# A change to a kernel

A Trainium2 kernel in Tile. Each change is traced through the code before it is run; then its result is given, and at the end why.

## The inputs

From the reference program:

~~~python
D_MODEL = 1024
BATCH = 1
SEQ = 256
DEPTH = 1
CHUNK = 64
Q_BLOCK = 2 * CHUNK
HEAD_DIM = 64
CONV_CH = 256
CONV_W = 3
SB_HEADS = 6
FOX_HEADS = 6
SB_DIM = SB_HEADS * HEAD_DIM
FOX_DIM = FOX_HEADS * HEAD_DIM
D_MIX = CONV_CH + SB_DIM + FOX_DIM
D_IN = 3 * CONV_CH + 3 * SB_DIM + 3 * FOX_DIM + FOX_HEADS
N_MOD = 6
N_EXPERTS = 32
TOP_K = 4
D_EXPERT = D_MODEL
SWIGLU_ALPHA = 1.702
SWIGLU_LIMIT = 7.0
EPS = 1e-6
kernel_name = 'hybrid_conv_stickbreak_fox_moe_adaln'
_drawn_inputs = setup_inputs
def setup_inputs(seed: int = 0) -> dict:
    key = jax.random.key(seed)
    ks = jax.random.split(key, 24)
    nrm = jax.random.normal
    f32 = jnp.float32
    L, D, E = DEPTH, D_MODEL, N_EXPERTS
    return {
        'x': nrm(ks[0], (BATCH, SEQ, D), f32),
        'c': nrm(ks[1], (BATCH, D), f32),
        'norm1_g': 1.0 + 0.05 * nrm(ks[2], (L, D), f32),
        'w_ada': 0.5 * D ** -0.5 * nrm(ks[3], (L, D, N_MOD * D), f32),
        'b_ada': 0.02 * nrm(ks[4], (L, N_MOD * D), f32),
        'w_in': D ** -0.5 * nrm(ks[5], (L, D, D_IN), f32),
        'conv_w': CONV_W ** -0.5 * nrm(ks[6], (L, CONV_W, CONV_CH), f32),
        'sb_q_g': 1.0 + 0.05 * nrm(ks[7], (L, HEAD_DIM), f32),
        'sb_k_g': 1.0 + 0.05 * nrm(ks[8], (L, HEAD_DIM), f32),
        'fox_q_g': 1.0 + 0.05 * nrm(ks[9], (L, HEAD_DIM), f32),
        'fox_k_g': 1.0 + 0.05 * nrm(ks[10], (L, HEAD_DIM), f32),
        'fox_f_b': 2.0 + 0.5 * nrm(ks[11], (L, FOX_HEADS), f32),
        'out_norm_g': 1.0 + 0.05 * nrm(ks[12], (L, D_MIX), f32),
        'w_out': D_MIX ** -0.5 * nrm(ks[13], (L, D_MIX, D), f32),
        'norm2_g': 1.0 + 0.05 * nrm(ks[14], (L, D), f32),
        'router_w': D ** -0.5 * nrm(ks[15], (L, D, E), f32),
        'router_b': 0.01 * nrm(ks[16], (L, E), f32),
        'w_mlp1': D ** -0.5 * nrm(ks[17], (L, E, D, 2 * D_EXPERT), f32),
        'b_mlp1': 0.01 * nrm(ks[18], (L, E, 2 * D_EXPERT), f32),
        'w_mlp2': D_EXPERT ** -0.5 * nrm(ks[19], (L, E, D_EXPERT, D), f32),
        'b_mlp2': 0.01 * nrm(ks[20], (L, E, D), f32),
    }
def setup_inputs(seed=0):
    import zlib
    import numpy as np
    out = dict(_drawn_inputs(seed))
    spreads = {}
    factors = {'sb_q_g': 5.896,
     'sb_k_g': 6.644,
     'fox_q_g': 6.262,
     'fox_k_g': 5.046,
     'router_b': 3.484,
     'b_mlp1': 28.214,
     'b_mlp2': 34.867}
    for name, (base, spread) in spreads.items():
        noise = np.random.default_rng([zlib.crc32(name.encode()), seed]).standard_normal(out[name].shape)
        drawn = base * np.exp(spread * noise) if base else spread * noise
        out[name] = __import__('jax').numpy.asarray(drawn.astype(out[name].dtype))
    for name, factor in factors.items():
        out[name] = (out[name] * factor).astype(out[name].dtype)
    return out
~~~

## The kernel

This version passes the check below.

~~~python
import itertools
from contextlib import ExitStack, contextmanager, nullcontext
import concourse.bass as bass
import concourse.tile as tile
from concourse import mybir
from concourse.masks import make_identity
from concourse._compat import with_exitstack
F32 = mybir.dt.float32
F32R = mybir.dt.float32r
BF16 = mybir.dt.bfloat16
I32 = mybir.dt.int32
U32 = mybir.dt.uint32
AF = mybir.ActivationFunctionType
ALU = mybir.AluOpType
AX = mybir.AxisListType
PSUM = bass.MemoryType.PSUM
P = 128
D = 1024
KD = D // P
S = 256
NT = S // P
NE = 32
TOPK = 4
HD = 64
EPS = 1e-6
BIG = -1.0e30
CH = 2048
KINDS = {"l": 7, "h": 8, "x": 2, "c": 3}
RING = "llllccchhhhhhxhhlllx"
CAP = 64
MORE = ((64, 32), (96, 64), (160, 64), (224, 32))
C_C, C_N1, C_N2, C_ON, C_CW, C_G = 0, 8, 16, 24, 32, 38
C_FB, C_RB, C_BC = 42, 48, 80
NP1 = 128
def bcast(ap, n):
    return ap.rearrange("p (a o) -> p a o", o=1).to_broadcast([ap.shape[0], ap.shape[1], n])
@with_exitstack
def trunk(ctx: ExitStack, tc: tile.TileContext, x_d, p1_d, p2_d, be_d, ada_d, win_d, wout_d, w1_d, w2_d, out_d):
    nc = tc.nc
    const = ctx.enter_context(tc.tile_pool(name="const", bufs=1))
    ring = ctx.enter_context(tc.tile_pool(name="ring", bufs=2))
    tmp = ctx.enter_context(tc.tile_pool(name="tmp", bufs=2))
    sm = ctx.enter_context(tc.tile_pool(name="sm", bufs=2))
    psA = ctx.enter_context(tc.tile_pool(name="psA", bufs=2, space=PSUM))
    psB = ctx.enter_context(tc.tile_pool(name="psB", bufs=2, space=PSUM))
    def big(kind, name):
        return ring.tile([P, CH], F32, tag=kind, bufs=KINDS[kind], name=name)
    def t2k(name, dtype=F32):
        return tmp.tile([P, 512], dtype, tag="t2", name=name)
    def t4o(name):
        return tmp.tile([P, 1024], F32, tag="o", bufs=1, name=name)
    def t1k(name, tag="aT"):
        return sm.tile([P, 256], F32, tag=tag, name=name)
    def pa(name):
        return psA.tile([P, 2, 512], F32, tag="A", name=name)
    def pj(name):
        return psB.tile([P, 512], F32, tag="J", name=name)
    def pb(name):
        return psB.tile([P, 512], F32, tag="B", name=name)
    last = []
    def mm(out, lhsT, rhs, start, stop):
        last[:] = [nc.tensor.matmul(out, lhsT, rhs, start=start, stop=stop, skip_group_check=True).ins]
    def turn(out, in_):
        last[:] = [nc.tensor.transpose(out, in_, ident).ins]
    def queue(*stages):
        for stage in stages:
            with tc.issue_after(last[0]) if last else nullcontext():
                stage()
    def mm3(out, lhsT, rhs, start, stop):
        for i, j in ((0, 0), (0, 1), (1, 0)):
            mm(out, lhsT[i].bitcast(F32R), rhs[j].bitcast(F32R), start and i + j == 0, stop and i == 1)
    def load(src, name, p=P, kind="l"):
        t = big(kind, name)[0:p, 0:src.shape[1]]
        nc.sync.dma_start(t, src)
        return t
    def split(t, name):
        hi, lo = big("h", f"{name}h"), big("h", f"{name}l")
        for i in range(2):
            cs = slice(i * CH // 2, (i + 1) * CH // 2)
            nc.scalar.copy(hi[:, cs].bitcast(F32R), t[:, cs])
            nc.vector.tensor_tensor(lo[:, cs].bitcast(F32R), t[:, cs], hi[:, cs], op=ALU.subtract)
        return hi, lo
    def view(pair, pattern, **kw):
        return tuple(t.rearrange(pattern, **kw) for t in pair)
    nc.scalar.preload_act_table_set("natural_log_exp_and_others")
    p1 = sm.tile([P, NP1], F32, tag="ox", name="p1")
    nc.scalar.dma_start(p1, p1_d)
    xr = const.tile([P, NT, D], F32, name="xr")
    nc.sync.dma_start(xr, x_d.rearrange("(t p) d -> p t d", p=P))
    fw, rw = t1k("fw"), t1k("rw")
    ident = const.tile([P, P], F32, name="ident")
    make_identity(nc, ident)
    one = const.tile([P, 1], F32, name="one")
    nc.vector.memset(one, 1.0)
    masks = big("c", "masks").rearrange("p (n c) -> p n c", c=P)
    nones, LT, NGE, zero, BD = (masks[:, i, :] for i in range(5))
    ONGT = masks[:, 5:7, :]
    NSB = masks[:, 7:10, :]
    NFX = masks[:, 10:13, :]
    ones = ONGT[:, 0, :]
    nc.vector.memset(ones, 1.0)
    nc.vector.memset(nones, -1.0)
    nc.vector.memset(zero, 0.0)
    def keep(out, src, fill, sign, op):
        nc.gpsimd.affine_select(out=out, in_=src, compare_op=op, fill=fill, base=0,
                                pattern=[[-sign, P]], channel_multiplier=sign)
    LE = sm.tile([P, P], F32, tag="ox", name="LE")
    keep(LE, ones, 0.0, -1, ALU.is_ge)
    keep(LT, ones, 0.0, -1, ALU.is_gt)
    keep(NGE, nones, 0.0, 1, ALU.is_ge)
    keep(ONGT[:, 1, :], ones, 0.0, 1, ALU.is_gt)
    GT = ONGT[:, 1, :]
    for t, sign, op in ((NSB, -1, ALU.is_gt), (NFX, 1, ALU.is_ge)):
        nc.vector.memset(t[:, 1, :], 0.0)
        for b in (0, 2):
            keep(t[:, b, :], zero, BIG, sign, op)
    nc.vector.memset(BD, 0.0)
    nc.vector.memset(BD[0:64, 0:64], 1.0)
    nc.vector.memset(BD[64:128, 64:128], 1.0)
    SELE = const.tile([P, NE], F32, name="SELE")
    for j in range(4):
        r = slice(32 * j, 32 * j + 32)
        nc.vector.tensor_copy(SELE[r, :], ident[r, r])
    SEL6 = SELE[:, 0:6]
    slots = const.tile([P, CAP + 32], F32, name="slots")
    iote = const.tile([P, NE], F32, name="iote")
    for t, base in ((slots, 1), (iote, 0)):
        n = t.shape[1]
        ints = t2k(f"iota{base}", I32)[:, 0:n]
        nc.gpsimd.iota(ints, pattern=[[1, n]], base=base, channel_multiplier=0)
        nc.vector.tensor_copy(t, ints)
    epsc = const.tile([P, 1], F32, name="epsc")
    nc.vector.memset(epsc, EPS)
    def rsqrt_mean(out, in_, n):
        nc.scalar.activation(out, in_, AF.Ln, scale=1.0 / n, bias=epsc)
        nc.scalar.activation(out, out, AF.Exp, scale=-0.5)
    hT2 = tuple(big("c", f"hT{i}").rearrange("p (k s) -> p k s", k=KD) for i in "hl")
    xn = big("x", "xn").rearrange("p (t d) -> p t d", t=NT)
    hT = big("x", "hT").rearrange("p (k s) -> p k s", k=KD)
    qkSB = big("x", "qkSB")
    v = big("x", "v").rearrange("p (t n) -> p t n", t=NT)
    ada, win, wout = {}, {}, {}
    order = "a0 a4 w0 a1 w6 a5 a2 a6 a3 a7 p0 w1 w7 p1 w2 w3 a8 a12 w4 a9 a16 w5 a10 a13 w8 a11 a17 w9 a14 a18 w10 a20 a15 w11 a19 a21 a22 a23 o1 o2 o3"
    for name in order.split():
        kind, c = name[0], int(name[1:])
        if kind == "p":
            nc.sync.dma_start((fw, rw)[c], p2_d[c])
        else:
            tiles, src = {"a": (ada, ada_d), "w": (win, win_d), "o": (wout, wout_d)}[kind]
            tiles[c] = load(src[c], name)
    be = const.tile([P, 768], F32, name="be")
    nc.sync.dma_start(be, be_d)
    silu = const.tile([P, KD], F32, name="silu")
    nc.scalar.activation(silu, p1[:, C_C:C_C + KD], AF.Exp, scale=-1.0)
    nc.vector.tensor_scalar(silu, silu, 1.0, None, op0=ALU.add)
    nc.vector.reciprocal(silu, silu)
    nc.vector.tensor_mul(silu, silu, p1[:, C_C:C_C + KD])
    silu_row = t4o("silurow")
    ps = pa("silurow").rearrange("p b n -> p (b n)")
    for k in range(KD):
        mm(ps[:, k * P:(k + 1) * P], silu[:, k:k + 1].to_broadcast([P, P]), ident, True, True)
    nc.scalar.copy(silu_row[:, 0:512], ps[:, 0:512])
    nc.vector.tensor_copy(silu_row[:, 512:D], ps[:, 512:D])
    mods = const.tile([P, 6, KD], F32, name="mods")
    bada = p1[:, C_BC:C_BC + 48].rearrange("p (m k) -> p m k", m=6)
    def mod(m, c):
        w = ada[4 * m + c].rearrange("p (i k) -> p i k", i=2)
        for i in range(2):
            k = 2 * c + i
            nc.vector.scalar_tensor_tensor(w[:, i], w[:, i], 1.0, silu_row, op0=ALU.mult, op1=ALU.mult,
                                           accum_out=mods[:, m, k:k + 1])
    def biased(m, n, c):
        cs = slice(2 * c, 2 * c + 2)
        nc.vector.tensor_tensor(mods[:, m:m + n, cs], mods[:, m:m + n, cs], bada[:, m:m + n, cs], op=ALU.add)
    def shift_scale(m, c, gain):
        biased(m, 2, c)
        cs = slice(2 * c, 2 * c + 2)
        nc.vector.scalar_tensor_tensor(mods[:, m + 1, cs], mods[:, m + 1, cs], 1.0, p1[:, gain + 2 * c:gain + 2 * c + 2],
                                       op0=ALU.add, op1=ALU.mult)
    def on_rows(ps, m, c):
        for i in range(2):
            mm(ps[:, i * P:(i + 1) * P], mods[:, m, 2 * c + i:2 * c + i + 1].to_broadcast([P, P]), ident, True, True)
    xn2 = const.tile([P, NT, D], F32, name="xn2")
    scratch = itertools.cycle((xn2[:, 0, :], xn2[:, 1, :]))
    for t in range(NT):
        ss = sm.tile([P, 1], F32, tag="ss", name=f"n1ss{t}")
        nc.scalar.activation(xn2[:, t, :], xr[:, t, :], AF.Square, accum_out=ss)
        rsqrt_mean(ss, ss, D)
        nc.vector.tensor_scalar(xn[:, t, :], xr[:, t, :], ss, None, op0=ALU.mult)
    t1, s1 = mods[:, 0, :], mods[:, 1, :]
    turned1 = {}
    def turn1(c):
        turned1[c] = pb(f"hTps{c}").rearrange("p (k s) -> p k s", k=2)
        for i in range(2):
            for t in range(NT):
                k = 2 * c + i
                turn(turned1[c][:, i, t * P:(t + 1) * P], xn[:, t, k * P:(k + 1) * P])
    def ada1(c):
        for m in range(2):
            mod(m, c)
        shift_scale(0, c, C_N1)
    def modulated1(c):
        for i in range(2):
            k = 2 * c + i
            tr = turned1[c][:, i, :]
            nc.vector.tensor_scalar(hT[:, k, :], tr, s1[:, k:k + 1], t1[:, k:k + 1], op0=ALU.mult, op1=ALU.add)
            nc.scalar.copy(hT2[0][:, k, :].bitcast(F32R), hT[:, k, :])
            nc.vector.tensor_tensor(hT2[1][:, k, :].bitcast(F32R), hT[:, k, :], hT2[0][:, k, :], op=ALU.subtract)
    gains = const.tile([P, 4], F32, name="gains")
    nc.vector.tensor_copy(gains, p1[:, C_G:C_G + 4])
    for j in (0, 2):
        nc.vector.tensor_scalar(gains[:, j:j + 1], p1[:, C_G + j:C_G + j + 1], HD ** -0.5, None, op0=ALU.mult)
    class Proj:
        def __init__(self, c, ps=None):
            self.c, self.ps = c, pj(f"pr{c}") if ps is None else ps
            self.w = view(split(win[c], f"win{c}"), "p (k n) -> p k n", k=KD)
            self.k = 0
        def steps(self, n=KD):
            a, b = (hT2, self.w) if 6 <= self.c <= 8 else (self.w, hT2)
            for k in range(self.k, self.k + n):
                for j in range(2):
                    mm3(self.ps[:, j * S:(j + 1) * S], [x[:, k, j * P:(j + 1) * P] for x in a], [x[:, k, :] for x in b],
                        k == 0 and j == 0, k == KD - 1)
            self.k += n
            return self.ps
    def proj(c):
        return Proj(c).steps()
    def v_cols(ps, c):
        at = (c - 6) * S
        nc.scalar.copy(v[:, :, at:at + S], ps.rearrange("p (t n) -> p t n", t=NT))
    def qk_norm(ps, i):
        sq = t2k(f"qksq{i}")
        nc.scalar.activation(sq, ps, AF.Square)
        ps2 = pb(f"qkss{i}")
        mm(ps2, BD, sq, True, True)
        rsqrt_mean(sq, ps2, HD)
        mixer, pair = i // 3, i % 3
        for j in range(2):
            nc.vector.scalar_tensor_tensor(qk[mixer][:, 2 * pair + j, :], ps[:, j * S:(j + 1) * S],
                                           gains[:, 2 * mixer + j:2 * mixer + j + 1],
                                           sq[:, j * S:(j + 1) * S], op0=ALU.mult, op1=ALU.mult)
    def two(t):
        return t[:, 0:768].rearrange("p (h s) -> p h s", h=2), t[:, 1024:1792].rearrange("p (h s) -> p h s", h=2)
    def sb_scores(pair):
        q, k = qk[0][:, 2 * pair, :], qk[0][:, 2 * pair + 1, :]
        ps = pa(f"sb{pair}")
        for blk in range(2):
            for j in range(2):
                r = slice(64 * j, 64 * j + 64)
                if blk == 0:
                    mm(ps[:, j, 0:256], k[r, 0:P], q[r, :], True, False)
                else:
                    mm(ps[:, j, 256:384], k[r, P:S], q[r, P:S], False, True)
        z = ps[:, :, 0:384]
        e, r = two(big("h", f"sbt{pair}"))
        nc.scalar.activation(e, z, AF.Abs)
        nc.scalar.activation(e, e, AF.Exp, scale=-1.0)
        nc.scalar.activation(e, e, AF.Ln, bias=1.0)
        nc.vector.scalar_tensor_tensor(r, z, 0.0, e, op0=ALU.max, op1=ALU.add)
        for b in (0, 2):
            blk_ = r[:, :, b * P:(b + 1) * P]
            nc.vector.tensor_mul(blk_, blk_, LT.rearrange("p (o s) -> p o s", o=1).to_broadcast([P, 2, P]))
        return ps, e, r
    def sb_weights(ps, e, r):
        for j in range(2):
            mm(ps[:, j, 0:384], NGE, r[:, j, :], False, False)
            mm(ps[:, j, P:S], nones, r[:, j, 256:384], False, True)
        for j in range(2):
            nc.vector.tensor_tensor(e[:, j, :], ps[:, j, 0:384], NSB.rearrange("p b s -> p (b s)"), op=ALU.add)
        nc.scalar.activation(e, e, AF.Exp)
        return e
    def values(w, chunk):
        ps = pb(f"pv{chunk}")
        head = 2 * (chunk - 2)
        for t in range(NT):
            for j in range(2):
                o = ps[64 * j:64 * j + 64, 0:256] if t == 0 else ps[64 * j:64 * j + 64, P:S]
                rhs = w[:, j, 0:256] if t == 0 else w[:, j, 256:384]
                mm(o, v[:, t, (head + j) * HD:(head + j + 1) * HD], rhs, t == 0, t == 1)
        sq = next(scratch)
        nc.scalar.copy(sq[:, 512:512 + S], ps[:, 0:S])
        nc.scalar.activation(sq[:, 0:S], sq[:, 512:512 + S], AF.Square)
        return sq
    def head_norm(sq, chunk):
        ps = pb(f"hnps{chunk}")
        mm(ps[:, 0:S], BD, sq[:, 0:S], True, True)
        rsqrt_mean(sq[:, 256:256 + S], ps[:, 0:S], HD)
        nc.vector.scalar_tensor_tensor(yT[:, chunk, :], sq[:, 512:512 + S], p1[:, C_ON + chunk:C_ON + chunk + 1],
                                       sq[:, 256:256 + S], op0=ALU.mult, op1=ALU.mult)
    logf = const.tile([P, NT, 6], F32, name="logf")
    def forget_gate():
        ps = pb("flog")
        for h in range(2):
            for j in range(4):
                k = 2 * j + h
                mm(ps[32 * j:32 * j + 32, :S], fw[:, 32 * k:32 * k + 32], hT[:, k, :], h == 0, h == 1)
        part = sm.tile([P, 256], F32, tag="part", name="flogp")
        nc.scalar.copy(part, ps[:, :S])
        ps = pb("flogt")
        for t in range(NT):
            mm(ps[:, 8 * t:8 * t + 6], part[:, t * P:(t + 1) * P], SEL6, True, True)
        f = sm.tile([P, NT, 6], F32, tag="f", name="f")
        g = sm.tile([P, NT, 6], F32, tag="f", name="g")
        nc.vector.tensor_tensor(f, ps[:, 0:16].rearrange("p (t n) -> p t n", t=NT)[:, :, 0:6],
                                p1[:, C_FB:C_FB + 6].rearrange("p (o n) -> p o n", o=1).to_broadcast([P, NT, 6]),
                                op=ALU.add)
        nc.scalar.activation(g, f, AF.Abs)
        nc.scalar.activation(g, g, AF.Exp, scale=-1.0)
        nc.scalar.activation(g, g, AF.Ln, bias=1.0)
        nc.vector.scalar_tensor_tensor(logf, f, 0.0, g, op0=ALU.min, op1=ALU.subtract)
    def fox_scores(pair):
        q, k = qk[1][:, 2 * pair, :], qk[1][:, 2 * pair + 1, :]
        tt = big("h", f"fxt{pair}")
        fa = tt[:, 0:512].rearrange("p (j t s) -> p j t s", j=2, t=2)
        w = tt[:, 1024:1792].rearrange("p (h s) -> p h s", h=2)
        for j in range(2):
            for t in range(NT):
                nc.scalar.activation(fa[:, j, t, :], LE, AF.Copy, scale=logf[:, t, 2 * pair + j:2 * pair + j + 1])
        ps = pa(f"fx{pair}")
        for blk in range(2):
            for j in range(2):
                r = slice(64 * j, 64 * j + 64)
                if blk == 0:
                    mm(ps[:, j, 0:P], q[r, 0:P], k[r, 0:P], True, False)
                else:
                    mm(ps[:, j, P:384], q[r, P:S], k[r, :], False, False)
        for j in range(2):
            h = 2 * pair + j
            mm(ps[:, j, 0:P], fa[:, j, 0, :], GT, False, False)
            mm(ps[:, j, P:S], logf[:, 0, h:h + 1].to_broadcast([P, P]), GT, False, False)
            mm(ps[:, j, P:384], fa[:, j, 1, :], ONGT.rearrange("p b s -> p (b s)"), False, True)
        st = sm.tile([P, 2, 3, 2], F32, tag="st", name=f"st{pair}")
        for j in range(2):
            nc.vector.tensor_tensor(w[:, j, :], ps[:, j, 0:384], NFX.rearrange("p b s -> p (b s)"), op=ALU.add)
            for b, cols in ((0, slice(0, P)), (1, slice(P, 384))):
                nc.vector.tensor_reduce(st[:, j, 0, b:b + 1], w[:, j, cols], axis=AX.X, op=ALU.max)
            nc.vector.tensor_scalar(st[:, j, 0, :], st[:, j, 0, :], -1.0, None, op0=ALU.mult)
            for b, cols in ((0, slice(0, P)), (1, slice(P, 384))):
                nc.scalar.activation(w[:, j, cols], w[:, j, cols], AF.Exp, bias=st[:, j, 0, b:b + 1],
                                     accum_out=st[:, j, 1, b:b + 1])
            nc.vector.reciprocal(st[:, j, 2, :], st[:, j, 1, :])
            for b, cols in ((0, slice(0, P)), (1, slice(P, 384))):
                nc.scalar.activation(w[:, j, cols], w[:, j, cols], AF.Copy, scale=st[:, j, 2, b:b + 1])
        return tt, w
    def fox_weights(tt, w, pair):
        ps = pa(f"fxT{pair}")
        wT = tt[:, 0:768].rearrange("p (h s) -> p h s", h=2)
        for j in range(2):
            for b in range(3):
                turn(ps[:, j, b * P:(b + 1) * P], w[:, j, b * P:(b + 1) * P])
        nc.scalar.copy(wT, ps[:, :, 0:384])
        return wT
    def conv_taps(ps, b):
        tt = next(scratch)
        nc.scalar.copy(tt[:, 0:S], ps[:, 0:S])
        vp = tt[:, 256:256 + S + 2]
        nc.vector.memset(vp[:, 0:2], 0.0)
        nc.vector.tensor_mul(vp[:, 2:], tt[:, 0:S], ps[:, S:2 * S])
        cw = p1[:, C_CW + 3 * b:C_CW + 3 * b + 3]
        y = sm.tile([P, S], F32, tag="part", name=f"cy{b}")
        nc.vector.tensor_scalar(y, vp[:, 0:S], cw[:, 0:1], None, op0=ALU.mult)
        nc.vector.scalar_tensor_tensor(y, vp[:, 1:S + 1], cw[:, 1:2], y, op0=ALU.mult, op1=ALU.add)
        nc.vector.scalar_tensor_tensor(y, vp[:, 2:S + 2], cw[:, 2:3], y, op0=ALU.mult, op1=ALU.add)
        return y
    def conv_out(ps, y, b):
        sq = next(scratch)
        nc.vector.tensor_mul(sq[:, 512:512 + S], y, ps[:, b * S:(b + 1) * S])
        nc.scalar.activation(sq[:, 0:S], sq[:, 512:512 + S], AF.Square)
        return sq
    g1 = sm.tile([P, D], F32, tag="xg", bufs=1, name="g1")
    g2 = const.tile([P, 512], F32, name="g2")
    t2, s2 = mods[:, 3, :], mods[:, 4, :]
    def gate_row(m, c):
        ps = pb(f"row{m}{c}")[:, 0:256]
        on_rows(ps, m, c)
        if m == 2:
            nc.scalar.copy(g1[:, 256 * c:256 * c + 256], ps)
        else:
            r = slice(0, 64) if c < 2 else slice(64, 128)
            nc.scalar.copy(g2[r, 256 * (c % 2):256 * (c % 2) + 256], ps[r, :])
    def gate_cols(m, c):
        mod(m, c)
        biased(m, 1, c)
    ops = {}
    def out_proj(t, ks, first=False, last=False, ns=(0, 1)):
        if t not in ops:
            ops[t] = pa(f"op{t}")
        ps = ops[t]
        for i, k in enumerate(ks):
            for n in ns:
                mm(ps[:, n, :], yT[:, k, t * P:(t + 1) * P], wout[k // 2][:, k % 2 * D + n * 512:k % 2 * D + (n + 1) * 512],
                   first and i == 0, last and i == len(ks) - 1)
    two_ps = pa("pr17")
    early = {}
    def begin(c, ps=None):
        early[c] = Proj(c, ps)
    def steps(c, n=KD):
        early[c].steps(n - early[c].k)
    queue(lambda: turn1(0),
          lambda: ada1(0),
          lambda: begin(0),
          lambda: turn1(1),
          lambda: modulated1(0),
          lambda: ada1(1),
          lambda: modulated1(1),
          lambda: begin(6),
          lambda: steps(0, 4),
          lambda: turn1(2),
          lambda: ada1(2),
          lambda: turn1(3),
          lambda: steps(6, 4),
          lambda: modulated1(2),
          lambda: ada1(3),
          lambda: steps(0, 6),
          lambda: modulated1(3),
          lambda: steps(6, 6),
          lambda: begin(1, two_ps[:, 0, :]),
          lambda: steps(1, 6),
          lambda: steps(0),
          lambda: steps(6),
          lambda: steps(1),
          lambda: begin(7, two_ps[:, 1, :]),
          lambda: steps(7))
    qk = [t.rearrange("p (i s) -> p i s", s=S) for t in (qkSB, big("h", "qkFX"))]
    yT = big("h", "yT").rearrange("p (k s) -> p k s", k=KD)
    for t in (qk[1], yT):
        nc.vector.tensor_copy(t[:, 0, 0:1], one)
    forget_gate()
    qk_norm(early[0].ps, 0)
    v_cols(early[6].ps, 6)
    qk_norm(early[1].ps, 1)
    v_cols(early[7].ps, 7)
    wout[0] = load(wout_d[0], "o0", kind="x")
    a2 = proj(2)
    s0 = sb_scores(0)
    gate_cols(2, 0)
    mod(3, 0)
    a3 = proj(3)
    s1_ = sb_scores(1)
    qk_norm(a2, 2)
    gate_row(2, 0)
    gate_cols(2, 1)
    w0 = sb_weights(*s0)
    mod(4, 0)
    a4 = proj(4)
    qk_norm(a3, 3)
    d0 = values(w0, 2)
    gate_row(2, 1)
    gate_cols(2, 2)
    shift_scale(3, 0, C_N2)
    w1 = sb_weights(*s1_)
    s2_ = sb_scores(2)
    mod(3, 1)
    a5 = proj(5)
    head_norm(d0, 2)
    qk_norm(a4, 4)
    d1 = values(w1, 3)
    f0 = fox_scores(0)
    gate_row(2, 2)
    gate_cols(2, 3)
    w2 = sb_weights(*s2_)
    mod(4, 1)
    a8 = proj(8)
    head_norm(d1, 3)
    qk_norm(a5, 5)
    v_cols(a8, 8)
    d2 = values(w2, 4)
    gate_row(2, 3)
    shift_scale(3, 1, C_N2)
    f1 = fox_scores(1)
    x0 = fox_weights(*f0, 0)
    mod(3, 2)
    a9 = proj(9)
    head_norm(d2, 4)
    d3 = values(x0, 5)
    y0 = conv_taps(a9, 0)
    f2 = fox_scores(2)
    x1 = fox_weights(*f1, 1)
    mod(4, 2)
    gate_cols(5, 0)
    a10 = proj(10)
    head_norm(d3, 5)
    d4 = values(x1, 6)
    y1 = conv_taps(a10, 1)
    shift_scale(3, 2, C_N2)
    gate_cols(5, 1)
    x2 = fox_weights(*f2, 2)
    mod(3, 3)
    a11 = proj(11)
    head_norm(d4, 6)
    d5 = values(x2, 7)
    gate_cols(5, 2)
    d6 = conv_out(a11, y0, 0)
    mod(4, 3)
    out_proj(0, (2, 3), first=True)
    head_norm(d5, 7)
    head_norm(d6, 0)
    gate_cols(5, 3)
    d7 = conv_out(a11, y1, 1)
    out_proj(0, (4, 5))
    head_norm(d7, 1)
    shift_scale(3, 3, C_N2)
    out_proj(0, (6, 7, 0, 1), last=True)
    weight = const.tile([P, NT, NE], F32, name="gate")
    ss2 = const.tile([P, NT, 2], F32, name="ss2")
    def residual(t, n):
        cs = slice(512 * n, 512 * n + 512)
        y = t2k(f"n2j{t}{n}")
        nc.vector.tensor_mul(y, ops[t][:, n, :], g1[:, cs])
        nc.vector.tensor_add(xr[:, t, cs], xr[:, t, cs], y)
        nc.scalar.activation(y, xr[:, t, cs], AF.Square, accum_out=ss2[:, t, n:n + 1])
    rstd2 = const.tile([P, NT], F32, name="rstd2")
    def norm2(t):
        r = rstd2[:, t:t + 1]
        nc.vector.tensor_add(r, ss2[:, t, 0:1], ss2[:, t, 1:2])
        rsqrt_mean(r, r, D)
        nc.scalar.activation(xn2[:, t, 0:512], xr[:, t, 0:512], AF.Copy, scale=r)
        nc.vector.tensor_scalar(xn2[:, t, 512:D], xr[:, t, 512:D], r, None, op0=ALU.mult)
    h2T = {}
    def turned2(t):
        h2T[t] = (sm.tile([P, D], F32, tag="xg", bufs=1, name="h2T") if t else t4o("h2T0")).rearrange("p (k s) -> p k s", k=KD)
        for b in range(2):
            ps = pb(f"h2ps{t}{b}")
            for i in range(4):
                k = 4 * b + i
                turn(ps[:, i * P:(i + 1) * P], xr[:, t, k * P:(k + 1) * P])
            o = h2T[t][:, 4 * b:4 * b + 4, :]
            ps = ps.rearrange("p (k s) -> p k s", k=4)
            if b:
                nc.vector.tensor_copy(o, ps)
            else:
                nc.scalar.copy(o, ps)
    logits = {}
    lg, mask, gi, top, idx, idf, tw, rs = [], [], [], [], [], [], [], []
    def router_tiles():
        all_ = t4o("router")
        at = 0
        for out, n in ((lg, NE), (mask, NE), (gi, NE), (top, 8), (idx, 8), (idf, 8), (tw, 8), (rs, 3)):
            for t in range(NT):
                out.append(all_[:, at:at + n])
                at += n
    def logit(t):
        ps = pb(f"lg{t}")
        for h in range(2):
            for j in range(4):
                k = 4 * h + j
                mm(ps[32 * j:32 * j + 32, 0:P], rw[:, NE * k:NE * (k + 1)], h2T[t][:, k, :], h == 0, h == 1)
        part = sm.tile([P, 256], F32, tag="part", name=f"lgp{t}")
        nc.scalar.copy(part[:, 0:P], ps[:, 0:P])
        logits[t] = part
    def route(t):
        ps = pb(f"lgt{t}")
        mm(ps[:, 0:NE], logits[t][:, 0:P], SELE, True, True)
        nc.vector.scalar_tensor_tensor(lg[t], ps[:, 0:NE], rstd2[:, t:t + 1], rc, op0=ALU.mult, op1=ALU.add)
        nc.vector.max(top[t], lg[t])
        nc.vector.max_index(idx[t].bitcast(U32), top[t], lg[t])
        nc.vector.tensor_copy(idf[t], idx[t].bitcast(U32))
        for i in range(TOPK):
            which = idf[t][:, i:i + 1]
            if i == 0:
                nc.vector.tensor_scalar(mask[t], iote, which, None, op0=ALU.is_equal)
            else:
                nc.vector.scalar_tensor_tensor(mask[t], iote, which, mask[t], op0=ALU.is_equal, op1=ALU.add)
    def gates(t):
        nc.vector.tensor_scalar(rs[t][:, 0:1], top[t][:, 0:1], -1.0, None, op0=ALU.mult)
        nc.scalar.activation(tw[t][:, 0:TOPK], top[t][:, 0:TOPK], AF.Exp, bias=rs[t][:, 0:1],
                             accum_out=rs[t][:, 1:2])
        nc.vector.reciprocal(rs[t][:, 2:3], rs[t][:, 1:2])
        nc.vector.tensor_scalar(tw[t][:, 0:TOPK], tw[t][:, 0:TOPK], rs[t][:, 2:3], None, op0=ALU.mult)
        for i in range(TOPK):
            which = idf[t][:, i:i + 1]
            w = tw[t][:, i:i + 1]
            if i == 0:
                nc.vector.tensor_scalar(weight[:, t, :], iote, which, w, op0=ALU.is_equal, op1=ALU.mult)
            else:
                nc.vector.tensor_scalar(gi[t], iote, which, w, op0=ALU.is_equal, op1=ALU.mult)
                nc.vector.tensor_add(weight[:, t, :], weight[:, t, :], gi[t])
    rc = const.tile([P, NE], F32, name="rc")
    rwk = rw.rearrange("p (k n) -> p k n", k=KD)
    part = t1k("rcp", "part")
    nc.vector.tensor_tensor(part.rearrange("p (k n) -> p k n", k=KD), rwk, bcast(t2, NE), op=ALU.mult)
    nc.vector.tensor_reduce(rc, part.rearrange("p (k n) -> p n k", k=KD), axis=AX.X, op=ALU.add)
    ps = pb("rc")
    mm(ps[:, 0:NE], one.to_broadcast([P, P]), rc, True, True)
    nc.vector.tensor_tensor(rc, ps[:, 0:NE], p1[:, C_RB:C_RB + NE], op=ALU.add)
    nc.vector.tensor_tensor(rwk, rwk, bcast(s2, NE), op=ALU.mult)
    for n in range(2):
        residual(0, n)
    pos = const.tile([P, NT, NE], F32, name="pos")
    def place(t):
        ps = pb(f"pos{t}")[:, 0:NE]
        if t:
            mm(ps, one.to_broadcast([P, P]), mask[0], True, False)
        mm(ps, LE, mask[t], t == 0, True)
        nc.vector.tensor_tensor(pos[:, t, :], ps, mask[t], op=ALU.mult)
    def onehot(oh, base, m, es, pos):
        at = slots[:, base:base + m].rearrange("p (o c) -> p o c", o=1).to_broadcast([P, len(es), m])
        nc.vector.tensor_tensor(oh, at, bcast(pos[:, es[0]:es[0] + len(es)], m), op=ALU.is_equal)
    def gather(ps, oh, t, w):
        for k in range(KD):
            mm(ps[:, k * w:(k + 1) * w], xn2[:, t, k * P:(k + 1) * P], oh.rearrange("p e c -> p (e c)"),
               t == 0 and k * w % 512 == 0, t == NT - 1)
    def modulated2(xg, ps, w):
        for k in range(KD):
            o = xg[:, k].rearrange("p e c -> p (e c)")
            if k % 2:
                nc.vector.tensor_scalar(o, ps[:, k * w:(k + 1) * w], s2[:, k:k + 1], t2[:, k:k + 1],
                                        op0=ALU.mult, op1=ALU.add)
            else:
                nc.scalar.activation(o, ps[:, k * w:(k + 1) * w], AF.Identity, scale=s2[:, k:k + 1], bias=t2[:, k:k + 1])
    def slots_first(sc, og, name):
        ps = pb(f"og{name}")
        for t in range(NT):
            turn(ps[:, t * P:(t + 1) * P], og[:, t].rearrange("p e c -> p (e c)"))
        nc.scalar.copy(sc, ps[:, 0:S])
    ready = {}
    class Prepare:
        def __init__(self, e):
            self.e = e
            self.oh = sm.tile([P, NT, 2, CAP], F32, tag="part", name=f"oh{e}")
            self.ps = pa(f"xg{e}").rearrange("p b m -> p (b m)")
        def half(self, t):
            onehot(self.oh[:, t], 0, CAP, [self.e, self.e + 1], pos[:, t])
            gather(self.ps, self.oh[:, t], t, 2 * CAP)
        def rest(self):
            e = self.e
            xg = sm.tile([P, KD, 2, CAP], F32, tag="xg", bufs=1, name=f"xg{e}")
            modulated2(xg, self.ps, 2 * CAP)
            og = sm.tile([P, NT, 2, CAP], F32, tag="part", name=f"og{e}")
            ox = sm.tile([P, NT, 2, 32], F32, tag="ox", name=f"ox{e}")
            sc = sm.tile([P, S], F32, tag="sc", name=f"sc{e}")
            for t in range(NT):
                if e == 0:
                    gates(t)
                onehot(ox[:, t], CAP, 32, [e, e + 1], pos[:, t])
                nc.vector.tensor_tensor(og[:, t], self.oh[:, t], bcast(weight[:, t, e:e + 2], CAP), op=ALU.mult)
            slots_first(sc, og, e)
            for i in range(2):
                ready[e + i] = xg[:, :, i, :], sc, ox[:, :, i, :]
    def prepare(e):
        p = Prepare(e)
        for t in range(NT):
            p.half(t)
        p.rest()
    out_proj(1, range(KD), True, True, (0,))
    turned2(0)
    norm2(0)
    residual(1, 0)
    out_proj(1, range(0, 4), True, False, (1,))
    logit(0)
    router_tiles()
    route(0)
    out_proj(1, range(4, KD), False, True, (1,))
    residual(1, 1)
    p0 = Prepare(0)
    queue(lambda: place(0), lambda: gate_row(5, 0), lambda: turned2(1), lambda: norm2(1), lambda: logit(1), lambda: route(1), lambda: p0.half(0), lambda: gate_row(5, 1), lambda: place(1), lambda: gate_row(5, 2), lambda: p0.half(1), lambda: gate_row(5, 3))
    ps = pb("cnt")
    for t in range(NT):
        mm(ps[0:1, 0:NE], one, mask[t], t == 0, t == NT - 1)
    cnt = const.tile([1, NE], I32, name="cnt")
    p0.rest()
    nc.vector.tensor_copy(cnt, ps[0:1, 0:NE])
    w1s, w2s = {}, {}
    todo = [(e, i) for e in range(NE) for i in range(12)]
    def prefetch(n):
        for _ in range(min(n, len(todo))):
            e, i = todo.pop(0)
            t = big(RING[(12 * e + i) % len(RING)], f"we{e}_{i}")
            nc.sync.dma_start(t, w1_d[e, i] if i < 8 else w2_d[e, i - 8])
            (w1s if i < 8 else w2s).setdefault(e, []).append(t)
    prefetch(len(RING))
    def expert_row(e, j, m):
        return ident[:, 4 * e + j:4 * e + j + 1].to_broadcast([P, m])
    def first(u, e, G, xg, m, name, a=None):
        n = 512 * m // P
        c = P // m // 2
        out = [u[m * q:m * q + m, 0:2 * n].rearrange("p (s n) -> p s n", s=2) for q in range(P // m)]
        for q, o in enumerate(out):
            b = be[:, 0:512].rearrange("p (s c n) -> p c s n", s=2, c=c)
            mm(o, expert_row(e, 2 * G + q // c, m), b[:, q % c], True, False)
        for k in range(KD):
            w = w1s[e][4 * G + k // 2][:, k % 2 * D:(k % 2 + 1) * D].rearrange("p (h s c n) -> p h c s n", h=2, s=2, c=c)
            for q, o in enumerate(out):
                mm(o, xg[:, k], w[:, q // c, q % c], False, k == KD - 1)
        t = t2k(f"sw{name}")
        gl, sg = t[:, 0:n], t[:, n:2 * n]
        if a is None:
            a = t1k(f"a{name}", "partp")
        ln = a[:, 0:n]
        nc.vector.tensor_scalar(gl, u[:, 0:n], 7.0, None, op0=ALU.min)
        nc.scalar.activation(sg, gl, AF.Sigmoid, scale=1.702)
        nc.vector.tensor_scalar(ln, u[:, n:2 * n], 7.0, -7.0, op0=ALU.min, op1=ALU.max)
        nc.vector.scalar_tensor_tensor(ln, ln, 1.0, gl, op0=ALU.add, op1=ALU.mult)
        nc.vector.tensor_mul(ln, ln, sg)
        return ln
    def turned(ln, m, aT, name):
        n = 512 * m // P
        ps = pb(f"aT{name}")
        for j in range(n // P):
            turn(ps[:, j * P:(j + 1) * P], ln[:, j * P:(j + 1) * P])
        nc.scalar.copy(aT.rearrange("p j s -> p (j s)"), ps[:, 0:n])
    def second(ps, e, G, aT, m):
        n = D * m // P
        if G == 0:
            for j in range(4):
                q, at = j * 256 // n, j * 256 % n
                mm(ps[m * q:m * q + m, at:at + 256], expert_row(e, j, m), be[:, 512:768], at == 0, False)
        jobs = []
        k = 4 * G
        for q in range(P // m):
            for j in range(n // 2 // P):
                jobs.append((aT[:, j, m * q:m * q + m], w2s[e][k // 2][:, k % 2 * D:(k % 2 + 1) * D]))
                k += 1
        for i, (lhsT, w) in enumerate(jobs):
            for q in range(P // m):
                mm(ps[m * q:m * q + m, 0:n], lhsT, w[:, q * n:(q + 1) * n], False, G == 1 and i == len(jobs) - 1)
    def scatter(o, sc, name):
        for t in range(NT):
            y = pa(f"y{name}_{t}")
            for h in range(2):
                mm(y[:, h, :], sc[:, t * P:(t + 1) * P], o[:, h * 512:h * 512 + 512], True, True)
            nc.vector.tensor_add(xr[:, t, :], xr[:, t, :], y.rearrange("p h m -> p (h m)"))
    def gather32(xg, oh, name):
        ps = pb(f"xg{name}")[:, 0:256]
        for t in range(NT):
            x = xn2[:, t, :].rearrange("p (k q i) -> p q k i", k=KD, q=4)
            for q in range(4):
                mm(ps[32 * q:32 * q + 32, :].rearrange("p (k i) -> p k i", k=KD), oh[:, t], x[:, q], t == 0, t == 1)
        nc.vector.transpose(xg.rearrange("p k c -> p (k c)"), ps)
        nc.vector.tensor_tensor(xg, xg, bcast(s2, 32), op=ALU.mult)
        nc.vector.tensor_tensor(xg, xg, bcast(t2, 32), op=ALU.add)
    def more(e, a, aT, base, m):
        name = f"{e}_{base}"
        n, c = D * m // P, P // m
        xg = t2k(f"xg{name}")[:, 0:KD * m].rearrange("p (k c) -> p k c", k=KD)
        og, sc = (t1k(f"{x}{name}", "part") for x in ("og", "sc"))
        og = og.rearrange("p (t e c) -> p t e c", t=NT, e=c)
        if base == CAP:
            oh = ready[e][2]
        else:
            oh = a[:, 0:NT * m].rearrange("p (t e c) -> p t e c", t=NT, e=1)
            past = sm.tile([P, NT, 1], F32, tag="past", bufs=1, name=f"past{name}")
            nc.vector.tensor_scalar(past, pos[:, :, e:e + 1], float(base), None, op0=ALU.subtract)
            for t in range(NT):
                onehot(oh[:, t], 0, m, [0], past[:, t])
            oh = oh[:, :, 0, :]
        if m == 32:
            gather32(xg, oh, name)
        else:
            ps = pa(f"xg{name}").rearrange("p b m -> p (b m)")
            for t in range(NT):
                gather(ps, oh[:, t].rearrange("p (e c) -> p e c", e=1), t, m)
            modulated2(xg.rearrange("p k (e c) -> p k e c", e=1), ps, m)
        for t in range(NT):
            nc.vector.tensor_scalar(og[:, t], oh[:, t:t + 1, :].to_broadcast([P, c, m]), weight[:, t, e:e + 1], None, op0=ALU.mult)
        slots_first(sc, og, name)
        us = pa(f"u{name}")
        ps = pa(f"o{name}")[:, 0, :]
        half = [slice(n // 2 * G % 256, n // 2 * G % 256 + n // 2) for G in range(2)]
        def inner_columns(G):
            first(us[:, G, :], e, G, xg, m, f"{name}_{G}", a[:, half[G]])
        def result(G):
            x = aT[:, half[G]].rearrange("p (j s) -> p j s", s=P)
            turned(a[:, half[G]], m, x, f"{name}_{G}")
            second(ps, e, G, x, m)
        inner_columns(0)
        if m == 32:
            inner_columns(1)
            result(0)
        else:
            result(0)
            inner_columns(1)
        result(1)
        o = t2k(f"o{name}")[:, 0:n]
        if c == 2:
            nc.vector.tensor_mul(o, ps[:, 0:n], g2)
        else:
            for q in range(c):
                r = slice(m * q, m * q + m)
                nc.vector.tensor_mul(o[r, :], ps[r, 0:n], g2[r, q % 2 * n:q % 2 * n + n])
        for t in range(NT):
            for i in range(c // 2):
                y = pa(f"y{name}_{t}{i}")
                for h in range(2):
                    r = slice(m * (2 * i + h), m * (2 * i + h) + m)
                    mm(y[:, h, 0:n], sc[r, t * P:(t + 1) * P], o[r, :], True, True)
                x = xr[:, t, 2 * i * n:2 * (i + 1) * n].rearrange("p (h n) -> p h n", h=2)
                nc.vector.tensor_add(x, x, y[:, :, 0:n])
    def if_more(n_e, e, a, aT, blocks=MORE):
        with tc.If(n_e > blocks[0][0]):
            more(e, a, aT, *blocks[0])
            if blocks[1:]:
                if_more(n_e, e, a, aT, blocks[1:])
    def overflow(e):
        n_e = nc.values_load(cnt[0:1, e:e + 1], min_val=0, max_val=S)
        if_more(n_e, e, t1k(f"am{e}", "partp"), t1k(f"aTm{e}"))
    @contextmanager
    def behind_branch():
        traced = nc.cur_bb.bb.instructions
        n, branch = len(traced), traced[-1].name
        yield
        for i in traced[n:]:
            if i.engine == mybir.EngineType.PE:
                tc.add_manual_dep(i, branch, mybir.DependencyInfo(mybir.DependencyClass.NoSync, mybir.DependencyReason.DATA))
    late = None
    for e in range(NE):
        if e:
            prefetch(4)
        xg, sc, _ = ready[e]
        aT = [t1k(f"aT{e}_{G}").rearrange("p (j s) -> p j s", j=2) for G in range(2)]
        if e == 0:
            overflow(e)
        with tc.issue_after(last[0]) if e else behind_branch():
            a = first(pj(f"u{e}_0"), e, 0, xg, CAP, f"{e}_0")
        if late:
            scatter(*late)
        turned(a, CAP, aT[0], f"{e}_0")
        a = first(pj(f"u{e}_1"), e, 1, xg, CAP, f"{e}_1")
        if e % 2 and e + 1 < NE:
            prepare(e + 1)
        ps = pj(f"o{e}")
        second(ps, e, 0, aT[0], CAP)
        if e:
            overflow(e)
        prefetch(8)
        turned(a, CAP, aT[1], f"{e}_1")
        second(ps, e, 1, aT[1], CAP)
        if e % 2 == 0:
            o = t4o(f"o{e}")
        for h in range(2):
            r = slice(64 * h, 64 * h + 64)
            nc.vector.tensor_mul(o[64 * (e % 2):64 * (e % 2) + 64, 512 * h:512 * h + 512], ps[r, :], g2[r, :])
        late = (o, sc, str(e)) if e % 2 else None
        del w1s[e], w2s[e]
    o, sc, _ = late
    ys = [pa(f"y{t}") for t in range(NT)]
    for h in range(2):
        cs = slice(512 * h, 512 * h + 512)
        for t in range(NT):
            mm(ys[t][:, h, :], sc[:, t * P:(t + 1) * P], o[:, cs], True, True)
            nc.vector.tensor_add(xr[:, t, cs], xr[:, t, cs], ys[t][:, h, :])
            (nc.sync, nc.scalar)[t].dma_start(out_d[t * P:(t + 1) * P, cs], xr[:, t, cs])
def _layout(inp):
    import numpy as np
    f = {k: np.asarray(v) for k, v in inp.items()}
    def cols(v, n=P):
        return v.reshape(-1, n).T
    def rows(v, n):
        return np.broadcast_to(v.reshape(1, -1), (P, n))
    w_in = f["w_in"][0]
    twice = lambda v: np.concatenate([v, v]).reshape(P, 1)
    fw = np.concatenate([w_in[:, 3072:], np.zeros((D, 26), np.float32)], axis=1)
    fw = fw.reshape(KD, P, 32).transpose(1, 0, 2).reshape(P, KD * 32)
    p1 = np.concatenate([
        cols(f["c"][0]), cols(f["norm1_g"][0]), cols(f["norm2_g"][0]), cols(f["out_norm_g"][0]),
        f["conv_w"][0].reshape(3, 2, P).transpose(2, 1, 0).reshape(P, 6),
        twice(f["sb_q_g"][0]), twice(f["sb_k_g"][0]), twice(f["fox_q_g"][0]), twice(f["fox_k_g"][0]),
        rows(f["fox_f_b"][0], 6), rows(f["router_b"][0], NE),
        cols(f["b_ada"][0]),
    ], axis=1)
    b1 = f["b_mlp1"][0].reshape(NE, 4, 256, 2).transpose(0, 1, 3, 2).reshape(NE * 4, 512)
    be = np.concatenate([b1, f["b_mlp2"][0].reshape(NE * 4, 256)], axis=1)
    rw = f["router_w"][0].reshape(KD, P, NE).transpose(1, 0, 2).reshape(P, KD * NE)
    w1 = f["w_mlp1"][0].reshape(NE, KD // 2, 2, P, 2, 2, 256, 2)
    w1 = w1.transpose(0, 4, 1, 3, 2, 5, 7, 6).reshape(NE, 8, P, CH)
    pick = []
    for m in range(2):
        q0 = 768 + m * 1152
        for pr in range(3):
            pick += [(q0 + 128 * pr, 128), (q0 + 384 + 128 * pr, 128)]
    pick += [(768 + 768, 384), (1920 + 768, 384)]
    pick += [(256, 128), (512, 128), (384, 128), (640, 128), (0, 256)]
    win = np.concatenate([w_in[:, a:a + n] for a, n in pick], axis=1)
    def blocks(w, n):
        return w.reshape(KD, P, -1, n).transpose(2, 1, 0, 3).reshape(-1, P, KD * n)
    return {
        "x": f["x"][0], "p1": p1, "p2": np.stack([fw, rw]), "be": be,
        "ada": f["w_ada"][0].reshape(D, 24, 2, P).transpose(1, 3, 2, 0).reshape(24, P, CH), "win": blocks(win, 256),
        "wout": f["w_out"][0].reshape(4, 2, P, D).transpose(0, 2, 1, 3).reshape(4, P, CH),
        "w1": w1,
        "w2": f["w_mlp2"][0].reshape(NE, 4, 2, P, D).transpose(0, 1, 3, 2, 4).reshape(NE, 4, P, CH),
    }
def kernel(**inputs):
    import numpy as np
    import concourse.bacc as bacc
    from concourse.bass_utils import run_bass_kernel_spmd
    arrays = {f"in_{k}": np.ascontiguousarray(v) for k, v in _layout(inputs).items()}
    nc = bacc.Bacc("TRN2", target_bir_lowering=False, num_devices=1)
    args = [nc.dram_tensor(k, v.shape, mybir.dt.from_np(v.dtype), kind="ExternalInput").ap() for k, v in arrays.items()]
    args.append(nc.dram_tensor("out", (S, D), F32, kind="ExternalOutput").ap())
    with tile.TileContext(nc) as tc:
        trunk(tc, *args)
    r = run_bass_kernel_spmd(nc, [arrays], core_ids=[0])
    return r.results[0]["out"].reshape(1, S, D)
~~~

## The check

Each version is built for the chip and then run in the instruction-level simulator with its race detector on. The run must end, and the outputs must be finite and agree with the reference within bounds. A version can fail by a data race, a semaphore race, a deadlock, NaN or inf, wrong values, a read of memory that it has not written, or a refusal by the build. The simulator fills memory that was never written with NaN and refuses most reads of bytes that still belong to an earlier tile. Tile gives a tile its slot at its first write; tiles of one tag take their slots in the order in which the code first writes them, while other ready work may be reordered; a deadlock over slots is found when the kernel is built.

## Change 1, to the kernel above

~~~diff
--- before.py
+++ after.py
@@ -378,6 +378,8 @@
         else:
             r = slice(0, 64) if c < 2 else slice(64, 128)
             nc.scalar.copy(g2[r, 256 * (c % 2):256 * (c % 2) + 256], ps[r, :])
+            r = slice(32 * c, 32 * c + 32)
+            nc.vector.tensor_tensor(be[r, 512:768], be[r, 512:768], ps[r, :], op=ALU.mult)
     def gate_cols(m, c):
         mod(m, c)
         biased(m, 1, c)
@@ -659,6 +661,13 @@
         mm(ps[0:1, 0:NE], one, mask[t], t == 0, t == NT - 1)
     cnt = const.tile([1, NE], I32, name="cnt")
     p0.rest()
+    gateT = const.tile([P, S], F32, name="gateT")
+    for t in range(NT):
+        rep = sm.tile([P, 4, NE], F32, tag="part", name=f"gate4_{t}")
+        nc.vector.tensor_copy(rep, weight[:, t, :].rearrange("p (o n) -> p o n", o=1).to_broadcast([P, 4, NE]))
+        ps_ = pb(f"gateT{t}")[:, 0:P]
+        turn(ps_, rep.rearrange("p j n -> p (j n)"))
+        nc.scalar.copy(gateT[:, t * P:(t + 1) * P], ps_)
     nc.vector.tensor_copy(cnt, ps[0:1, 0:NE])
     w1s, w2s = {}, {}
     todo = [(e, i) for e in range(NE) for i in range(12)]
@@ -670,7 +679,8 @@
             (w1s if i < 8 else w2s).setdefault(e, []).append(t)
     prefetch(len(RING))
     def expert_row(e, j, m):
-        return ident[:, 4 * e + j:4 * e + j + 1].to_broadcast([P, m])
+        at = NE * j + e
+        return ident[:, at:at + 1].to_broadcast([P, m])
     def first(u, e, G, xg, m, name, a=None):
         n = 512 * m // P
         c = P // m // 2
@@ -701,10 +711,6 @@
         nc.scalar.copy(aT.rearrange("p j s -> p (j s)"), ps[:, 0:n])
     def second(ps, e, G, aT, m):
         n = D * m // P
-        if G == 0:
-            for j in range(4):
-                q, at = j * 256 // n, j * 256 % n
-                mm(ps[m * q:m * q + m, at:at + 256], expert_row(e, j, m), be[:, 512:768], at == 0, False)
         jobs = []
         k = 4 * G
         for q in range(P // m):
@@ -713,12 +719,16 @@
                 k += 1
         for i, (lhsT, w) in enumerate(jobs):
             for q in range(P // m):
-                mm(ps[m * q:m * q + m, 0:n], lhsT, w[:, q * n:(q + 1) * n], False, G == 1 and i == len(jobs) - 1)
-    def scatter(o, sc, name):
+                mm(ps[m * q:m * q + m, 0:n], lhsT, w[:, q * n:(q + 1) * n], G == 0 and i == 0, G == 1 and i == len(jobs) - 1)
+    def scatter(o, sc, name, bias=False):
         for t in range(NT):
             y = pa(f"y{name}_{t}")
+            if bias:
+                for j in range(4):
+                    r = slice(NE * j, NE * j + NE)
+                    mm(y[:, j // 2, j % 2 * 256:j % 2 * 256 + 256], gateT[r, t * P:(t + 1) * P], be[r, 512:768], j % 2 == 0, False)
             for h in range(2):
-                mm(y[:, h, :], sc[:, t * P:(t + 1) * P], o[:, h * 512:h * 512 + 512], True, True)
+                mm(y[:, h, :], sc[:, t * P:(t + 1) * P], o[:, h * 512:h * 512 + 512], not bias, True)
             nc.vector.tensor_add(xr[:, t, :], xr[:, t, :], y.rearrange("p h m -> p (h m)"))
     def gather32(xg, oh, name):
         ps = pb(f"xg{name}")[:, 0:256]
@@ -808,19 +818,20 @@
             prefetch(4)
         xg, sc, _ = ready[e]
         aT = [t1k(f"aT{e}_{G}").rearrange("p (j s) -> p j s", j=2) for G in range(2)]
-        if e == 0:
+        early = e < 2
+        if early:
             overflow(e)
-        with tc.issue_after(last[0]) if e else behind_branch():
+        with behind_branch() if early else tc.issue_after(last[0]):
             a = first(pj(f"u{e}_0"), e, 0, xg, CAP, f"{e}_0")
         if late:
-            scatter(*late)
+            scatter(*late, e == 2)
         turned(a, CAP, aT[0], f"{e}_0")
         a = first(pj(f"u{e}_1"), e, 1, xg, CAP, f"{e}_1")
         if e % 2 and e + 1 < NE:
             prepare(e + 1)
         ps = pj(f"o{e}")
         second(ps, e, 0, aT[0], CAP)
-        if e:
+        if not early:
             overflow(e)
         prefetch(8)
         turned(a, CAP, aT[1], f"{e}_1")
@@ -858,8 +869,8 @@
         rows(f["fox_f_b"][0], 6), rows(f["router_b"][0], NE),
         cols(f["b_ada"][0]),
     ], axis=1)
-    b1 = f["b_mlp1"][0].reshape(NE, 4, 256, 2).transpose(0, 1, 3, 2).reshape(NE * 4, 512)
-    be = np.concatenate([b1, f["b_mlp2"][0].reshape(NE * 4, 256)], axis=1)
+    b1 = f["b_mlp1"][0].reshape(NE, 4, 256, 2).transpose(1, 0, 3, 2).reshape(4 * NE, 512)
+    be = np.concatenate([b1, f["b_mlp2"][0].reshape(NE, 4, 256).transpose(1, 0, 2).reshape(4 * NE, 256)], axis=1)
     rw = f["router_w"][0].reshape(KD, P, NE).transpose(1, 0, 2).reshape(P, KD * NE)
     w1 = f["w_mlp1"][0].reshape(NE, KD // 2, 2, P, 2, 2, 256, 2)
     w1 = w1.transpose(0, 4, 1, 3, 2, 5, 7, 6).reshape(NE, 8, P, CH)
~~~

### Trace

1. Hunks in order.
- `gate_row`, m=5: a VectorE multiply of `be[32c:32c+32, 512:768]` in place by `ps[r, :]` (tag "B" PSUM).
- `gateT` [128,256] in `const`; two `rep` tiles on tag "part"; two transposes into tag "B"; ScalarE copies out.
- `expert_row`: identity column `32j+e` in place of `4e+j`.
- `second`: four bias matmuls removed; `start` moves to `G == 0 and i == 0`.
- `scatter`: with `bias`, four K=32 matmuls into `y` (tag "A", two banks) before the K=128 ones, whose `start` becomes `not bias`.
- Loop: `overflow(e)` comes early for e=0,1; `bias` is set at e=2.
- `_layout`: rows of `be` ordered j-major.

2. Layout. `b1` after `transpose(1, 0, 3, 2)` has row `32j+e`, columns (s,n). `first` calls `expert_row(e, 2 * G + q // c, m)`; for e=5, G=1, m=64, q=1 that is j=3, row 101, which holds expert 5, quarter 3. The `b_mlp2` part has row `32j+e` holding columns 256j..256j+255. Indices agree.

3. Scaling of `be`. `on_rows(ps, 5, c)` writes on all 128 partitions the row `mods[:,5,2c+i]` laid along the free axis, so `ps[p, x]` is the gate of model column 256c+x. Rows 32c..32c+31 of `be` carry quarter c, so the product is `b2[e, d] * gate2[d]`. `be` is written by `nc.sync.dma_start(be, be_d)` earlier; each c runs once. One PSUM input, same start partition 0, 32, 64 or 96 for all operands: legal. The ScalarE copy and this VectorE read hit one bank of one tile from two engines, a pair that Tile serializes. `first` reads only `be[:, 0:512]`, so it is unaffected.

4. Slots of tag "part" (2 bufs). `p0` holds `oh0` and `og0`, both released once `og0` is transposed in `slots_first`. `gate4_0` needs one of these, reads `weight`, written for both t by `gates(t)` inside `p0.rest()`. `gate4_1` takes the other. Nothing that frees them waits on `rep`.

5. Slots of tag "B" (2 bufs). Could the `cnt` tile deadlock the new transposes? `pb("cnt")` holds one slot until `nc.vector.tensor_copy(cnt, ps[0:1, 0:NE])`, which depends only on the cnt matmuls. `og0`, `gateT0`, `gateT1` can take turns in the other slot, each freed by its ScalarE copy. The new name is `ps_`, so `ps` still means the count tile. No cycle.

6. Contents of `gateT`. `rep[p, 32j+e] = weight[p,t,e]`; transposed, `gateT[32j+e, 128t+p]` is the weight of token p for expert e. Both halves are written in full before e=2. The cost is 1 KiB per partition in `const`; growth is small, so the sum is skipped.

7. `second` start flags, m=64: n=512, jobs 4 per G. At G=0, i=0: q=0 writes partitions 0:64, q=1 writes 64:128, each with `start`. The Trainium skill, "PSUM — Partial Sum Buffer", states that such a start clears the bits only over the bank and the quadrants it writes, so q=1 leaves q=0's bits set. For m=32: n=256, four quadrants, same reasoning. All later matmuls accumulate over the same columns. Values hold.

8. Bias arithmetic. Old: each slot got `b2[e]`, times `g2`, scattered with weight w. New: once, `sum_e w[tok,e] * b2[e,d] * gate2[d]`, added at e=2 through `late` from e=1. Every routed token was served in the old code (slots plus overflow up to 256), so the sums are equal. The final scatter after e=31 needs no bias.

9. Bias matmuls by hand, t=0:
- j=0: out `y[:,0,0:256]`, bank A, operands at partitions 0:32, start.
- j=1: out `y[:,0,256:512]`, bank A, operands at 32:64, no start.
- j=2: out `y[:,1,0:256]`, bank B, operands at 64:96, start.
- j=3: out `y[:,1,256:512]`, bank B, operands at 96:128, no start.
In program order the bits are right: j=0 clears bank A, j=1 overwrites on clear bits, and the h matmuls accumulate on all 512 columns.

10. Can j=0 and j=1 write bank A together? The Trainium skill, "TensorE: Matmul & The Clock Gate", states that the row tile follows the start partition of the operands and that K=32 matmuls in distinct row groups run concurrently, starting a few ns apart. j=0 is row tile 0, j=1 row tile 32; both write all 128 output partitions of bank A. The PSUM page states that different row tiles may not access one bank at once, that software must synchronize them, and that such writes raise the collision error at 4 or more columns; here there are 256. Tile gives two TensorE instructions queue order only, which does not cover row tiles sharing one bank of one tile. Both matmuls only read their inputs, so no dependency through those adds a wait. No line stands between them. The passing code avoids exactly this: `sb_scores` sends row tile j to `ps[:, j]`, and `more` sends h to `y[:, h]`. The pair j=2, j=3 repeats the fault on bank B, and t=1 repeats both.

11. Row tile 96 as an operand: positions 0/32/64/96 are listed as legal tile positions, so a refusal on that ground is not indicated. Whether the builder itself rejects the shared bank, the Trainium skill does not say.

12. Early `overflow(1)`. Slots held at entry for e=1: `aT1_0`, `aT1_1` are not yet written, and `aT0_*` were released by `second` of e=0, so `aTm1` finds a slot of "aT". `am1` on "partp": e=0's `a` tiles are consumed by `turned`. `ready[1][2]` is `ox0`, live until `prepare(4)` needs its slot. `late` is None at e=1, and no "A" tile is held, so `us`, `ps`, `y` rotate as for e=0. `more` reads `w1s[1]`, `w2s[1]`, chunks 12..23: prefetched are 20, plus 8 at e=0, plus 4, so all exist. Ring slots for chunks 20..23 (l,l,l,l) come from chunks 0..3, freed by `first` of e=0; none waits on the branch. `behind_branch` takes the last traced instruction, which follows `overflow(e)` directly as before. The name `early` rebinds a dict that `begin` and `steps` no longer use. This part closes.

13. Removed block: the bias matmuls carried the start flags (replaced, step 7) and the read of `be`; no other wait goes with them.

14. Weighing. Indices, values and slots close. The one fault is step 10: two row tiles writing one PSUM bank and quadrant with only queue order, met in `scatter` at e=2 on every run, independent of the data. A build refusal, by space or by a check on this pattern, is possible but not shown by the printed lines. The forecast is a PSUM bank conflict reported as a data race.

Verdict before the run: it fails with a data race (chance of passing: 25 in 100).

### Result

The version failed with a data race.

~~~text
PsumBankConflict: PSUM bank conflict (core 0): PE WRITE(y1_0_3172) and the earlier PE WRITE(y1_0_3172) both use PSUM bank 0, partitions 0-31, and nothing orders them: the earlier instruction is PE instruction #951 and engine PE is only synchronized with PE instructions through #922. PSUM collision: two Tensor Engine matmuls from different row tiles (stationary operands at SBUF partitions 0 and 32, tiling mode 32x128) write the same PSUM bank quadrant (partitions 0-127 and 0-127) without ordering. The PE array runs different row tiles of one tiling mode concurrently; on trn2 this is NRT error 1004 (PSUM_COLLISION) at 4 or more fp32 columns per matmul and silently wrong sums at 1-2 columns.
Prior Instruction I-3173 :  PE Matmult out=[dt.float32@y1_0_3172_set:[[1024, 128], [1, 256]]] in=[dt.float32@be_214_set+512:[[768, 32], [1, 256]], dt.float32@gateT_1641_set:[[256, 32], [1, 128]]] start_tensor_calc=True stop_tensor_calc=False tile_size=(32, 128) tile_position=(0, 0) 
Current Instruction I-3174 :  PE Matmult out=[dt.float32@y1_0_3172_set+256:[[1024, 128], [1, 256]]] in=[dt.float32@be_214_set+25088:[[768, 32], [1, 256]], dt.float32@gateT_1641_set+8192:[[256, 32], [1, 128]]] start_tensor_calc=False stop_tensor_calc=False tile_size=(32, 128) tile_position=(32, 0) 
~~~

## Trying a fix

Step 10 found it: `y1_0_3172` is `scatter`'s first `y`, and I-3173 and I-3174 are its j=0 and j=1, row tiles 0 and 32, sharing bank 0. Each row tile needs a bank of its own, also for j=2 and j=3, as `more` does.

~~~diff
--- before.py
+++ after.py
@@ -723,11 +723,15 @@
     def scatter(o, sc, name, bias=False):
         for t in range(NT):
+            if bias:
+                for i in range(2):
+                    y = pa(f"yb{t}{i}")
+                    for h in range(2):
+                        r = slice(NE * (2 * i + h), NE * (2 * i + h) + NE)
+                        mm(y[:, h, 0:256], gateT[r, t * P:(t + 1) * P], be[r, 512:768], True, True)
+                    x = xr[:, t, 512 * i:512 * i + 512].rearrange("p (h n) -> p h n", h=2)
+                    nc.vector.tensor_add(x, x, y[:, :, 0:256])
             y = pa(f"y{name}_{t}")
-            if bias:
-                for j in range(4):
-                    r = slice(NE * j, NE * j + NE)
-                    mm(y[:, j // 2, j % 2 * 256:j % 2 * 256 + 256], gateT[r, t * P:(t + 1) * P], be[r, 512:768], j % 2 == 0, False)
             for h in range(2):
-                mm(y[:, h, :], sc[:, t * P:(t + 1) * P], o[:, h * 512:h * 512 + 512], not bias, True)
+                mm(y[:, h, :], sc[:, t * P:(t + 1) * P], o[:, h * 512:h * 512 + 512], True, True)
             nc.vector.tensor_add(xr[:, t, :], xr[:, t, :], y.rearrange("p h m -> p (h m)"))
     def gather32(xg, oh, name):
~~~

Each bias matmul now owns one bank of its tile, the shape `more` uses at m=32. A slot of tag "A" is reused only after its VectorE add, which orders the next row tiles. The four blocks land on columns 0, 256, 512 and 768 of `xr`. Four more "A" tiles rotate through two slots, each freed by its own add, and SBUF does not grow. What remains is a fault the race hid, chiefly in the early `overflow(1)`; steps 8 and 12 appear to hold. Chance of passing: 87 in 100.

The patched version passed the check.

The run confirms that the pair no longer meets in one bank and that the build, the race detector and the values accept the whole version; it was not run on a chip. The patch cures the fault. It gives up summing the biases in the PSUM tile of the slots: four more tag "A" tiles and four more VectorE adds into `xr` take their place. The early `overflow(1)` was not tested alone.

## Why change 1 failed

The rule comes from the Trainium skill, "PSUM — Partial Sum Buffer": different row tiles may not access one bank at once, and software must order them. Before the change, `second` contracted identity columns from `expert_row` against the whole `be[:, 512:768]`, so its bias matmuls had K=128 and one row tile. A chip would be harmed: status 1004 at 4 or more fp32 columns, here 256.

The trace in hindsight. The forecast was right, and step 10 decided it. One aside in step 12 is loosely put: "`ox0`, live until `prepare(4)` needs its slot". The tile is released after its last read; its bytes then stay in place until `ox4` is written there, so what `more` reads for expert 1 is sound. The doubts of steps 11 and 14 are settled: the build accepted space and the shared bank, and the simulator reported the conflict. The repeat on j=2, j=3 is not in the message, which reports one pair; the patched version puts those two in separate banks as well.

To carry over. When a change adds matmuls whose operands are partition slices starting at 0, 32, 64 or 96, list the PSUM bank and quadrants each one writes. Two row tiles of one tiling mode writing one bank and quadrant with only queue order collide even on disjoint columns.
